# A change to a kernel

A Trainium2 kernel in raw Bass. Each change is traced through the code before it is run; then its result is given, and at the end why.

## The inputs

From the reference program:

~~~python
D_MODEL = 1024
BATCH = 1
SEQ = 1024
DEPTH = 1
DEC_BATCH = 1
DEC_SEQ = 32
PAST_LEN = 1024
CHUNK = 64
N_META = 16
HEAD_DIM = 64
FOX_HEADS = 8
SB_HEADS = 8
FOX_WIDTH = FOX_HEADS * HEAD_DIM
SB_WIDTH = SB_HEADS * HEAD_DIM
Q_BLOCK = 128
NORM_EPS = 1e-6
MASK_VALUE = -1e30
PEER_HEADS = 8
PEER_N_KEYS = 128
PEER_N_EXPERTS = PEER_N_KEYS * PEER_N_KEYS
PEER_DK = 256
PEER_HALF = PEER_DK // 2
PEER_TOPK = 16
PEER_BLOCK = 256
IN_SIZES = (FOX_WIDTH, FOX_WIDTH, FOX_WIDTH, FOX_HEADS, SB_WIDTH, SB_WIDTH, SB_WIDTH, D_MODEL, D_MODEL)
IN_WIDTH = sum(IN_SIZES)
SPLIT_POINTS = tuple(int(s) for s in np.cumsum(IN_SIZES)[:-1])
kernel_name = "gated_fox_stickbreak_peer_stream_step"
_drawn_inputs = setup_inputs
def setup_inputs(seed: int = 0) -> dict:
    key = jax.random.key(seed)
    ks = jax.random.split(key, 24)
    nrm = lambda k, shape, s=1.0: jax.random.normal(k, shape, jnp.float32) * s
    cache_len = N_META + PAST_LEN
    return {
        "x_prompt": nrm(ks[0], (BATCH, SEQ, D_MODEL)),
        "x_sample": nrm(ks[1], (DEC_BATCH, DEC_SEQ, D_MODEL)),
        "cache_fox_k": nrm(ks[2], (DEPTH, DEC_BATCH, cache_len, FOX_HEADS, HEAD_DIM)),
        "cache_fox_v": nrm(ks[3], (DEPTH, DEC_BATCH, cache_len, FOX_HEADS, HEAD_DIM)),
        "cache_fox_logf": jax.nn.log_sigmoid(2.0 + nrm(ks[4], (DEPTH, DEC_BATCH, cache_len, FOX_HEADS), 0.5)),
        "cache_sb_k": nrm(ks[5], (DEPTH, DEC_BATCH, cache_len, SB_HEADS, HEAD_DIM)),
        "cache_sb_v": nrm(ks[6], (DEPTH, DEC_BATCH, cache_len, SB_HEADS, HEAD_DIM)),
        "meta_tokens": nrm(ks[7], (N_META, D_MODEL)),
        "norm_mix": 1.0 + nrm(ks[8], (DEPTH, D_MODEL), 0.02),
        "w_in": nrm(ks[9], (DEPTH, D_MODEL, IN_WIDTH), D_MODEL ** -0.5),
        "b_forget": 2.0 + nrm(ks[10], (DEPTH, FOX_HEADS), 0.1),
        "fox_q_norm": 1.0 + nrm(ks[11], (DEPTH, HEAD_DIM), 0.02),
        "fox_k_norm": 1.0 + nrm(ks[12], (DEPTH, HEAD_DIM), 0.02),
        "w_o_fox": nrm(ks[13], (DEPTH, FOX_WIDTH, D_MODEL), FOX_WIDTH ** -0.5),
        "w_o_sb": nrm(ks[14], (DEPTH, SB_WIDTH, D_MODEL), SB_WIDTH ** -0.5),
        "w_out": nrm(ks[15], (DEPTH, D_MODEL, D_MODEL), D_MODEL ** -0.5),
        "norm_ffn": 1.0 + nrm(ks[16], (DEPTH, D_MODEL), 0.02),
        "w_peer_q": nrm(ks[17], (DEPTH, D_MODEL, PEER_HEADS * PEER_DK), D_MODEL ** -0.5),
        "peer_sub_keys_1": nrm(ks[18], (DEPTH, PEER_N_KEYS, PEER_HALF), PEER_HALF ** -0.5),
        "peer_sub_keys_2": nrm(ks[19], (DEPTH, PEER_N_KEYS, PEER_HALF), PEER_HALF ** -0.5),
        "expert_u": nrm(ks[20], (DEPTH, PEER_N_EXPERTS, D_MODEL), D_MODEL ** -0.5),
        "expert_v": nrm(ks[21], (DEPTH, PEER_N_EXPERTS, D_MODEL), PEER_HEADS ** -0.5),
    }
def setup_inputs(seed=0):
    import zlib
    import numpy as np
    out = dict(_drawn_inputs(seed))
    spreads = {}
    factors = {'cache_fox_logf': 74.27,
     'norm_mix': 2.693,
     'fox_q_norm': 5.33,
     'fox_k_norm': 3.129,
     'norm_ffn': 4.852}
    for name, (base, spread) in spreads.items():
        noise = np.random.default_rng([zlib.crc32(name.encode()), seed]).standard_normal(out[name].shape)
        drawn = base * np.exp(spread * noise) if base else spread * noise
        out[name] = __import__('jax').numpy.asarray(drawn.astype(out[name].dtype))
    for name, factor in factors.items():
        out[name] = (out[name] * factor).astype(out[name].dtype)
    return out
~~~

## The kernel

This version passes the check below. Parts that the changes do not touch are left out, as marked.

~~~python
from contextlib import ExitStack
import concourse.bass as bass
from concourse import mybir
F32 = mybir.dt.float32
F32R = mybir.dt.float32r
BF16 = mybir.dt.bfloat16
U32 = mybir.dt.uint32
ALU = mybir.AluOpType
ACT = mybir.ActivationFunctionType
AX = mybir.AxisListType
P = 128
D = 1024
KD = D // P
HEADS = 8
DH = 64
# ... lines 16 to 18 left out
NS = 32
# ... lines 20 to 24 left out
SAMPLES = TILES - 1
EPS = 1e-6
MASK = -1e30
KINDS = 2
BANK = 512
# ... lines 30 to 32 left out
PAIRS = HEADS // 2
PW = 2 * DH
LOT = 4
NU = 10
ND = 4
# ... lines 38 to 45 left out
def first_row(t):
    return t * P
def query_rows(t):
    return P if t != SAMPLES else NS
# ... lines 50 to 63 left out
    def __init__(self, eng, sem, base=0):
        self.eng, self.sem, self.base, self.n = eng, sem, base, 0
# ... lines 66 to 70 left out
COLS = 10
NT = 4
SCRATCH = ("q_fox", "k_fox", None, "q_sb", "k_sb")
NEW = [(0, 1, SAMPLES), (2, 3, 4), (5, 6, 7), (), ()]
ABREAST = 3
SHARE = {"project": 1.4, "attend": 0.8, "outputs": 0.7, "y": 1.3, "merged": 0.7, "h": 1.3, "norm": 0.7, "turned": 0.7,
# ... lines 77 to 80 left out
class Projections:
    def __init__(self):
        self.staged, self.normed, self.turned = {}, {}, {}
# ... lines 84 to 87 left out
        for g, tiles in enumerate(NEW):
            for c in range(COLS):
                for ti, t in enumerate(tiles):
                    staged += 1
                    self.staged[g, c, ti] = staged
                    slot = self.slot(g, c, ti)
# ... lines 94 to 111 left out
    def slot(self, g, c, ti):
# ... lines 113 to 124 left out
def turn_groups(t):
    blocks = key_blocks(t)
    return [blocks[i:i + 4] for i in range(0, len(blocks), 4)]
class Plan:
    def __init__(self):
        self.units, self.pairs, self.cks = [], [], []
# ... lines 131 to 145 left out
        self.kind_no = [kinds[:n].count(kinds[n]) for n in range(len(kinds))]
# ... lines 147 to 166 left out
        for i, (g, sub, hp) in enumerate(self.pairs):
            total[i % 2] += 16 * (12 if sub[0] == SAMPLES else 8)
            self.pair_loaded.append(total[i % 2])
        self.tiles = [sum(subs, ()) for subs in WAVES]
        self.lots, self.kind_of = {}, {}
        for g in range(1, len(WAVES)):
            steps = [(("project", g, c), "project", SHARE["project"] * len(NEW[g]) / 2) for c in range(COLS if NEW[g] else 0)]
            steps += [(("attend", g, s), "attend", SHARE["attend"]) for s in range(self.end[g] - self.first[g])]
            steps += [(("merge", g, s), name[0], SHARE[name[0]]) for s, name in enumerate(merge_steps(self.tiles[g]))]
            first = self.tiles[g - 1][0] * LOTS
            count = self.tiles[g][0] * LOTS - first - (0 if g < len(WAVES) - 1 else LEFT)
            total, done = sum(w for _, _, w in steps), 0
            for step, kind, w in steps:
# ... lines 180 to 185 left out
    def on_dve(self, k):
        j = k
        kind = self.kind_of.get(k // LOT)
        if kind in ON_VECTOR:
# ... lines 190 to 196 stand in the diff
        steps.append(("queries", h, ready[0] if ready else None))
        picks = picks[len(ready):]
    steps += [("halves", x) for x in picks]
    return steps + [("experts", ti, part) for ti in range(len(tiles)) for part in range(EXPERT_PARTS)]
# ... lines 201 to 206 left out
def stream(nc, io, dram, keep, consts):
    plan = Plan()
    proj = Projections()
    cq = keep["cq"]
    ident, ident_b, masks, iota16 = consts["ident"], consts["ident_b"], consts["masks"], consts["iota16"]
# ... lines 212 to 214 left out
    with ExitStack() as ctx:
        sb = lambda n, s, d=F32: ctx.enter_context(nc.sbuf_tensor(n, s, d))
        sem = lambda n: ctx.enter_context(nc.semaphore(n))
# ... lines 218 to 221 left out
        rows_u = sb("rows_u", [P, 4, NK], U32)
        gw = sb("gw", [P, 4, NK])
        dots = [sb(f"dots{i}", [P, LOT]) for i in range(2)]
        gel = [sb(f"gel{i}", [P, LOT]) for i in range(2)]
# ... lines 226 to 232 stand in the diff
        sel = sb("sel", [P, NS])
        stat = sb("stat", [P, 2, 4])
        st = sb("st", [P, 4])
        ones = sb("ones", [P, 1])
        g_mix = sb("g_mix", [P, KD])
        gam = sb("gam", [P, 2, DH])
# ... lines 239 to 260 left out
        vt = [[vt0[k], carve(10, PW)] for k in range(KINDS)]
# ... lines 262 to 265 left out
        probt = [carve(10, P) for _ in range(2)]
# ... lines 267 to 270 left out
        ot = carve(KD, 2 * P)
# ... lines 272 to 296 left out
        assert at[0] <= gates_at + 2 * KINDS * D
        at[0] = gates_at + 2 * KINDS * D + KD * 2 * P
# ... lines 299 to 302 left out
        assert at[0] <= ARENA - KINDS * (KS + 10 * PW + 2 * P)
        tst += [xh[0][:, 0:BANK]]
        ct = xh[1][0:HEADS, 0:1 + 3 * P]
        xr = xh + [arena[:, ARENA - D:ARENA]]
        ls, cs = carve(KS)[0:HEADS], carve(KS)[0:HEADS]
# ... lines 308 to 314 stand in the diff
        xt_in, xg_ready = sem("xt_in"), sem("xg_ready")
        xr_in = [sem(f"xr_in{i}") for i in range(ABREAST)]
        rows_sq, ms_ready, rt_ready, rstd_ready = sem("rows_sq"), sem("ms_ready"), sem("rt_ready"), sem("rstd_ready")
        proj_ready, staged = sem("proj_ready"), sem("staged")
# ... lines 319 to 325 left out
        c_ready, cq_ready, cq_out = sem("c_ready"), sem("cq_ready"), sem("cq_out")
        sk_in = sem("sk_in")
        pair_in = [sem(f"pair_in{i}") for i in range(2)]
        ck_in = [sem(f"ck_in{i}") for i in range(3)]
# ... lines 330 to 336 stand in the diff
        x_in = [sem(f"x_in_m{i}") for i in range(2)]
# ... lines 338 to 344 stand in the diff
        h_sq, h_ms, h_rt, h_rs = sem("h_sq"), sem("h_ms"), sem("h_rt"), sem("h_rs")
        h_normed, nr_ready = sem("h_normed"), sem("nr_ready")
        h_stored = sem("h_stored")
# ... lines 348 to 382 left out
        def wait_chunk_used(eng, n):
# ... lines 384 to 398 left out
            elif c < 4:
                eng.wait_ge(y_ready, 2 * first + (c // 2 + 1) * nt)
            else:
                eng.wait_ge(h_ready, 2 * first + (c // 2 - 1) * nt)
        with nc.Block() as block:
            @block.sync
            def _(sp):
                def load_pair(i):
                    g, sub, hp = plan.pairs[i]
# ... lines 408 to 457 left out
                def load_rows(g):
# ... lines 459 to 466 left out
                    for ti, t in enumerate(NEW[g]):
                        r = rows_of(t)
                        sp.dma_start(xr[ti][0:r], io["x"][first_row(t):first_row(t) + r, :]).then_inc(xr_in[ti], 16)
# ... lines 470 to 480 left out
                def project(g):
                    if not g:
                        sp.dma_start(g_mix[:], io["norm_mix"]).then_inc(small_in, 16)
                        sp.dma_start(gam[:, 0, :], io["fox_q_norm"].partition_broadcast(P)).then_inc(small_in, 16)
                        sp.dma_start(gam[:, 1, :], io["fox_k_norm"].partition_broadcast(P)).then_inc(small_in, 16)
                        sp.dma_start(bf[:], io["b_forget"].partition_broadcast(P)).then_inc(small_in, 16)
                        sp.dma_start(wff[:], io["w_ff"].rearrange("(k p) n -> p k n", p=P)).then_inc(small_in, 16)
                        sp.dma_start(ls[:, 0:PAST], io["cache_logf_t"]).then_inc(small_in, 16)
# ... lines 489 to 494 left out
                    sp.dma_start(xt_third[:, :, 0:rows_of(t)],
                                 io["x_t"][:, first_row(t):first_row(t) + rows_of(t)].rearrange("(k p) n -> p k n", p=P)).then_inc(xt_in, 16)
                    if not g:
                        for i, name in enumerate(("sub_keys_1_t", "sub_keys_2_t")):
                            sp.dma_start(skt[:, i, :], io[name]).then_inc(sk_in, 16)
                    for c in range(COLS):
# ... lines 501 to 505 left out
                        if c == 7 and g:
                            for i in range(NT):
                                sp.wait_ge(t_stored[i], proj.all_t[g][i])
                            for ti in range(len(NEW[g])):
                                sp.wait_ge(s_stored[proj.slot(g, 4, ti)], proj.s_stored[g, 4, ti])
                                sp.wait_ge(s_stored[proj.slot(g, 5, ti)], proj.s_stored[g, 5, ti])
# ... lines 512 to 519 left out
                for g, tiles in enumerate(plan.tiles):
# ... lines 521 to 525 left out
                    for i, pair in enumerate(plan.pairs):
                        if pair[0] == g:
# ... lines 528 to 530 left out
                            load_ck(2 * i + 1)
                    sp.wait_ge(o_out, plan.end[g])
                    for c in range(NW):
                        load_chunk(g, c)
# ... lines 535 to 546 stand in the diff
                    for ti, t in enumerate(tiles):
                        r = query_rows(t)
                        sp.wait_ge(h_added, 2 * tiles[0] + len(tiles) + ti + 1)
                        sp.dma_start(dram["h"][first_row(t):first_row(t) + r, :], xh[ti][0:r]).then_inc(h_stored, 16)
# ... lines 551 to 555 left out
            def _(pool):
# ... lines 557 to 572 left out
                def load_tile(t):
# ... lines 574 to 580 left out
                    pool.dma_start(held[t % 2][0:r], dram["h"][first_row(t):first_row(t) + r, :]).then_inc(h_in, 16)
# ... lines 582 to 595 left out
            def _(pe):
                def scores(n):
                    g, pair, cki, hp, hh, t, ti, tj, k = plan.units[n]
                    r, w = query_rows(t), keys_of(t)
                    diag_at = w - r
                    half = slice(hh * DH, (hh + 1) * DH)
                    pe.wait_ge(pair_in[pair % 2], plan.pair_loaded[pair])
                    for m, c0, c1 in plan.pieces[n]:
# ... lines 604 to 607 left out
                        mm = nc.tensor.matmul(pb[0:r, m % 3, 0:c1 - c0], qt[k][pair % 2][half, tj * P:tj * P + r],
                                              kt[k][pair % 2][half, c0:c1], start=True, stop=not masked)
                        if masked:
                            m0 = max(diag_at, c0)
                            mm = nc.tensor.matmul(pb[0:r, m % 3, m0 - c0:c1 - c0], ident_b[:, 0:r],
                                                  masks[:, k, m0 - diag_at:c1 - diag_at], start=False, stop=True)
                        mm.then_inc(scored, 1)
                def turn(n, group):
                    g, pair, cki, hp, hh, t, ti, tj, k = plan.units[n]
                    r = query_rows(t)
                    i, blocks = plan.turns[n][group]
                    if group == 0:
                        pe.wait_ge(probs, n + 1)
                    if i >= 2:
                        pe.wait_ge(turned_out, i - 1)
                    for j, (slot, c0, w) in enumerate(blocks):
                        mm = nc.tensor.transpose(pb[0:w, 3 + i % 2, j * P:j * P + r], prob[k][plan.kind_no[n] % 2][0:r, c0:c0 + w],
                                                 ident[0:r, 0:r])
                    mm.then_inc(turned, 1)
                def values(n):
                    g, pair, cki, hp, hh, t, ti, tj, k = plan.units[n]
                    r = query_rows(t)
                    pe.wait_ge(turned_out, plan.turns[n][-1][0] + 1)
                    if n:
# ... lines 632 to 640 stand in the diff
                    for k in range(b * LOT, (b + 1) * LOT):
                        if plan.on_dve(k):
                            continue
                        n = pe_slots[k]
# ... lines 645 to 649 left out
                        for c in range(2):
                            mm = nc.tensor.matmul(pv[:, c * BANK:(c + 1) * BANK], diag[n % ND][:],
                                                  uv[k % NU][:, 1, c * BANK:(c + 1) * BANK], start=n == first, stop=n == last)
                        mm.then_inc(valued, 1)
                def fold():
                    pe.wait_ge(sel_made, 1)
                    pe.wait_ge(closed, 1)
                    for c in range(2):
                        mm = nc.tensor.matmul(pv[0:NS, c * BANK:(c + 1) * BANK], sel[:], held[SAMPLES % 2][:, c * BANK:(c + 1) * BANK],
                                              start=True, stop=True)
                    mm.then_inc(folded, 1)
# ... lines 661 to 664 left out
                def attend(g):
                    n0, units = plan.first[g], plan.end[g] - plan.first[g]
                    for s in range(-2, units + 2):
                        if 2 <= s:
                            values(n0 + s - 2)
                        turns = len(plan.turns[n0 + s - 1]) if 0 < s <= units else 0
                        for i in range(turns):
                            turn(n0 + s - 1, i)
                        if s + 2 < units:
                            scores(n0 + s + 2)
                        if 0 <= s < units:
                            beside(("attend", g, s))
                def merge(g):
                    tiles = plan.tiles[g]
# ... lines 679 to 696 stand in the diff
                            for ti, t in enumerate(tiles):
                                r = query_rows(t)
# ... lines 699 to 705 stand in the diff
                            if k == 0:
                                mm.then_inc(chunk_used, 1)
                    def turn_merged():
                        for ti, t in enumerate(tiles):
                            r = query_rows(t)
                            pe.wait_ge(merged, 2 * tiles[0] + nt + ti + 1)
                            if ti:
                                pe.wait_ge(mt_out, t)
                            for f in range(KD):
                                mm = nc.tensor.transpose(pturn[:, f, 0:r], gate[ti][0:r, 0, f * P:(f + 1) * P], ident[0:r, 0:r])
                            mm.then_inc(m_turned, 1)
                    def project_merged(c):
                        pe.wait_ge(mt_out, tiles[-1] + 1)
                        for half in range(2):
                            n = chunk(4 + c * 2 + half)
                            pe.wait_ge(chunk_in[n % NW], 16 * (n // NW + 1))
                            for ti, t in enumerate(tiles):
                                r = query_rows(t)
                                for f in range(4):
                                    mm = nc.tensor.matmul(pb[0:r, ti * 2 + c, :], mt[:, half * 4 + f, ti * P:ti * P + r],
                                                          wring[n % NW][:, f * BANK:(f + 1) * BANK],
                                                          start=half == 0 and f == 0, stop=half == 1 and f == 3)
                                if half:
                                    mm.then_inc(h_ready, 1)
                            if half == 0:
                                mm.then_inc(chunk_used, 1)
                    def turn_normed():
                        for ti, t in enumerate(tiles):
# ... lines 734 to 737 left out
                            for f in range(KD):
                                mm = nc.tensor.transpose(pturn[:, f, 0:r], nr[t % 3][0:r, f * P:(f + 1) * P], ident[0:r, 0:r])
                            mm.then_inc(n_turned, 1)
                    def queries(h):
# ... lines 742 to 747 left out
                        for half in range(2):
                            for f in range(KD):
                                mm = nc.tensor.matmul(pb[:, 4 + h % 2, half * 2 * P:half * 2 * P + width],
                                                      wring[n % NW][:, (f * 2 + half) * P:(f * 2 + half + 1) * P], n2t[:, f, 0:width],
                                                      start=f == 0, stop=f == KD - 1)
                        mm.then_inc(q_ready, 1)
                    def scores_of(h):
                        pe.wait_ge(q_out, wave_heads(g) + h + 1)
                        for ti, t in enumerate(tiles):
                            r = query_rows(t)
# ... lines 758 to 760 left out
                            for half in range(2):
                                mm = nc.tensor.matmul(pb[0:r, i % 4, (h % 2 * 2 + half) * P:(h % 2 * 2 + half + 1) * P],
                                                      qh[h % 2][:, half, ti * P:ti * P + r], skt[:, half, :], start=True, stop=True)
                            if h % 2:
                                mm.then_inc(s_ready, 1)
# ... lines 766 to 774 stand in the diff
                        elif step[0] == "h":
                            project_merged(step[1])
                        elif step[0] == "turned":
                            turn_normed()
                        elif step[0] == "queries":
# ... lines 780 to 786 left out
                def project(g):
                    tiles = NEW[g]
                    def forget():
                        for ti, t in enumerate(tiles):
                            for k in range(KD):
                                mm = nc.tensor.matmul(pf[0:rows_of(t), ti * HEADS:(ti + 1) * HEADS], x_turned(ti, k, rows_of(t)),
                                                      wff[:, k, :], start=k == 0, stop=k == KD - 1)
                        mm.then_inc(ff_ready, 1)
                    def column_half(c, half):
# ... lines 796 to 798 left out
                        for ti, t in enumerate(tiles):
# ... lines 800 to 802 left out
                            for f in range(4):
                                mm = nc.tensor.matmul(pb[0:r, proj.bank(g, c, ti), :], x_turned(ti, half * 4 + f, r), w[:, f, :],
                                                      start=half == 0 and f == 0, stop=half == 1 and f == 3)
                            if half:
                                mm.then_inc(proj_ready, 1)
                        if half == 0:
                            mm.then_inc(chunk_used, 1)
                    def turn_column(c, ti):
# ... lines 811 to 817 left out
                        for f in range(4):
                            mm = nc.tensor.transpose(pt[:, f * P:f * P + r], stage[proj.slot(g, c, ti)][0:r, f * P:(f + 1) * P], ident[0:r, 0:r])
                        mm.then_inc(col_turned, 1)
                    def turn_logs():
                        pe.wait_ge(logf_ready, g + 1)
                        for ti, t in enumerate(tiles):
                            r = rows_of(t)
                            mm = nc.tensor.transpose(pf[0:HEADS, ti * P:ti * P + r], logf[0:r, ti, :], ident[0:r, 0:r])
                        mm.then_inc(lt_ready, 1)
                    def turn_sums():
                        pe.wait_ge(c_ready, g + 2)
                        at = 1 if g else 1 + META
                        for ti, t in enumerate(tiles):
                            src = ct[:, at + ti * P:at + (ti + 1) * P] if t != SAMPLES else cs[:, PAST:KS]
                            mm = nc.tensor.transpose(pf[0:query_rows(t), ti * HEADS:(ti + 1) * HEADS], src, ident[0:HEADS, 0:HEADS])
                        mm.then_inc(cq_ready, 1)
# ... lines 834 to 869 left out
            def _(act):
                step = Chain(act, act_step)
                def magnitudes(n):
                    g, pair, cki, hp, hh, t, ti, tj, k = plan.units[n]
# ... lines 874 to 876 left out
                    if i >= 2:
                        before = plan.unit_of[1, i - 2]
                        act.wait_ge(turned, plan.turns[before][-1][0] + 1)
                        act.wait_ge(exponent, i - 1)
                    z, mag = prob[1][i % 2], low[i % 2]
                    for m, c0, c1 in plan.pieces[n]:
                        act.wait_ge(scored, m + 1)
                        nc.scalar.activation(z[0:r, c0:c1], pb[0:r, m % 3, 0:c1 - c0], ACT.Copy)
                        nc.scalar.activation(mag[0:r, c0:c1], pb[0:r, m % 3, 0:c1 - c0], ACT.Abs).then_inc(piece_taken[1], 1)
                    act.wait_ge(piece_taken[1], plan.taken[plan.pieces[n][-1][0]][1])
                    step(nc.scalar.activation(mag[0:r, 0:w], mag[0:r, 0:w], ACT.Exp, scale=-1.0))
                    nc.scalar.activation(mag[0:r, 0:w], mag[0:r, 0:w], ACT.Ln, bias=1.0).then_inc(magnitude, 1)
                def probabilities(n):
                    g, pair, cki, hp, hh, t, ti, tj, k = plan.units[n]
                    r, w, i = query_rows(t), keys_of(t), plan.kind_no[n]
# ... lines 892 to 899 stand in the diff
                def turn_out(n):
                    r = query_rows(plan.units[n][5])
                    if n >= 2:
                        act.wait_ge(summed_up, n - 1)
                    for i, blocks in plan.turns[n]:
                        act.wait_ge(turned, i + 1)
                        whole = [slot for slot, c0, w in blocks if w == P]
                        copies = [(j, slot, w) for j, (slot, c0, w) in enumerate(blocks) if w < P]
                        src = pb[:, 3 + i % 2, :].rearrange("p (j q) -> p j q", q=P)
                        if whole:
                            ins = nc.scalar.activation(probt[n % 2][:, whole[0]:whole[-1] + 1, 0:r], src[:, 0:len(whole), 0:r], ACT.Copy)
                        for j, slot, w in copies:
                            ins = nc.scalar.activation(probt[n % 2][0:w, slot, 0:r], src[0:w, j, 0:r], ACT.Copy)
                        ins.then_inc(turned_out, 1)
# ... lines 914 to 924 stand in the diff
                        if plan.on_dve(k):
                            continue
                        n = pe_slots[k]
                        if n >= ND:
                            act.wait_ge(valued, n - ND + 1)
                        nc.scalar.activation(diag[n % ND][:], ident[:], ACT.Copy,
                                             scale=wgt[b % 2][:, k % LOT:k % LOT + 1]).then_inc(diag_made, 1)
# ... lines 932 to 945 left out
                def attend(g):
                    n0, units = plan.first[g], plan.end[g] - plan.first[g]
                    nc.scalar.preload_act_table_set("natural_log_exp_and_others")
                    for s in range(-2, units + 2):
                        inside = 0 <= s < units
                        if 0 <= s + 1 < units:
                            magnitudes(n0 + s + 1)
                        if inside:
                            ahead(("attend", g, s))
                        if 0 < s <= units:
                            turn_out(n0 + s - 1)
                        if inside:
                            probabilities(n0 + s)
                        if s >= 2:
                            take_output(n0 + s - 2)
                        if inside:
                            behind(("attend", g, s))
                            if plan.lots.get(("attend", g, s), ()):
                                nc.scalar.preload_act_table_set("natural_log_exp_and_others")
# ... lines 965 to 975 stand in the diff
                            act.wait_ge(m_turned, t + 1)
                            nc.scalar.activation(mt[:, :, ti * P:ti * P + r], pturn[:, :, 0:r], ACT.Copy).then_inc(mt_out, 1)
                    def norm():
                        for ti, t in enumerate(tiles):
                            r = query_rows(t)
# ... lines 981 to 984 left out
                            nc.scalar.activation(row, xh[ti][0:r], ACT.Square, accum_out=st[0:r, 0:1]).then_inc(h_sq, 1)
# ... lines 986 to 988 left out
                            nc.scalar.activation(row, xh[ti][0:r], ACT.Copy, scale=st[0:r, 3:4]).then_inc(h_normed, 1)
                    def take_normed():
                        for ti, t in enumerate(tiles):
                            r = query_rows(t)
                            act.wait_ge(n_turned, t + 1)
                            nc.scalar.activation(n2t[:, :, ti * P:ti * P + r], pturn[:, :, 0:r], ACT.Copy).then_inc(n2_out, 1)
                    def take_queries(h):
                        act.wait_ge(q_ready, wave_heads(g) + h + 1)
                        if h >= 2 and h % 2 == 0:
                            act.wait_ge(s_made, g * PAIRS + h // 2)
                        if h >= 2 and h % 2:
                            act.wait_ge(s_ready, banks_before(g) + h // 2 * len(tiles))
                        nc.scalar.activation(qh[h % 2][:, :, 0:width], pb[:, 4 + h % 2, :].rearrange("p (a q) -> p a q", a=2)[:, :, 0:width],
# ... lines 1002 to 1010 stand in the diff
                        elif step[0] == "turned":
                            take_normed()
                        elif step[0] == "queries":
                            take_queries(step[1])
                        elif step[0] == "experts" and step[2] == EXPERT_PARTS - 2:
                            t = tiles[step[1]]
                            r = query_rows(t)
                            act.wait_ge(shifted, t + 1)
                            nc.scalar.activation(ex[0:r], ex[0:r], ACT.Exp).then_inc(expd, 1)
                        behind(("merge", g, s))
                def project(g):
                    tiles = NEW[g]
                    def turn_out_column(c, ti):
                        n, r = proj.turned[g, c, ti], rows_of(tiles[ti])
# ... lines 1025 to 1027 left out
                        nc.scalar.activation(tst[n % NT].rearrange("p (g t) -> p g t", g=4)[:, :, 0:r],
                                             pt.rearrange("p (g t) -> p g t", g=4)[:, :, 0:r], ACT.Copy,
                                             scale=DH ** -0.5 if c in (0, 3) else 1.0).then_inc(col_turned_out, 1)
                    def store_column(c):
                        for ti, t in enumerate(tiles):
                            r, sem = rows_of(t), s_stored[proj.slot(g, c, ti)]
                            row = stage[proj.slot(g, c, ti)]
                            if c == 1:
                                act.wait_ge(normed, proj.normed[g, c, ti])
                                store_rows(act, (io["fk_p"], io["fk_s"]), row, t, sem)
# ... lines 1038 to 1041 left out
                            elif c >= 6:
                                act.wait_ge(staged, proj.staged[g, c, ti])
                                act.dma_start(dram["gates"][first_row(t):first_row(t) + r, (c - 6) * BANK:(c - 5) * BANK], row[0:r]).then_inc(sem, 16)
# ... lines 1045 to 1051 left out
                    def take_column(c, ti):
                        r, slot = rows_of(tiles[ti]), proj.slot(g, c, ti)
                        act.wait_ge(proj_ready, proj.staged[g, c, ti])
                        if c >= 2:
                            if c - 2 in QK:
                                act.wait_ge(col_turned, proj.turned[g, c - 2, ti] + 1)
                            if proj.s_stored[g, c - 2, ti]:
                                act.wait_ge(s_stored[slot], proj.s_stored[g, c - 2, ti])
                        nc.scalar.activation(stage[slot][0:r], pb[0:r, proj.bank(g, c, ti), :], ACT.Sigmoid if c >= 6 else ACT.Copy,
                                             scale=rstd[0:r, ti:ti + 1]).then_inc(staged, 1)
# ... lines 1062 to 1066 left out
                    def logs():
                        act.wait_ge(ff_mag, tiles_to(g + 1))
                        for ti, t in enumerate(tiles):
                            r = rows_of(t)
                            step(nc.scalar.activation(ffa[0:r, ti], ffa[0:r, ti], ACT.Exp, scale=-1.0))
                            nc.scalar.activation(ffa[0:r, ti], ffa[0:r, ti], ACT.Ln, bias=1.0).then_inc(ff_log, 1)
                    def take_logs():
                        act.wait_ge(lt_ready, g + 1)
                        if g:
                            n = len(tiles) * P
                            nc.scalar.activation(lt[:, 1:1 + n], pf[0:HEADS, 0:n], ACT.Copy).then_inc(lt_out, 1)
                        else:
                            nc.scalar.activation(lt[:, 1 + META:1 + META + 2 * P], pf[0:HEADS, 0:2 * P], ACT.Copy).then_inc(lt_out, 1)
                            nc.scalar.activation(ls[:, PAST:KS], pf[0:HEADS, 2 * P:2 * P + NS], ACT.Copy).then_inc(lt_out, 1)
                            nc.scalar.activation(lt[:, 1:1 + META], pf[0:HEADS, 2 * P + NS:2 * P + LAST], ACT.Copy).then_inc(lt_out, 1)
                    if g:
                        act.wait_ge(named, plan.tiles[g][0])
                    for ti, t in enumerate(tiles):
                        r = rows_of(t)
                        act.wait_ge(xr_in[ti], 16 * (g + 1))
                        nc.scalar.activation(xr[ti][0:r], xr[ti][0:r], ACT.Square, accum_out=ss[0:r, ti:ti + 1]).then_inc(rows_sq, 1)
# ... lines 1088 to 1124 left out
            def _(dve):
                step = Chain(dve, dve_step)
                count = [0]
                def mark(ins):
# ... lines 1129 to 1141 stand in the diff
                    p = prob[k][i % 2]
                    if k == 0:
                        dve.wait_ge(ck_in[cki % 3], 16 * (cki // 3 + 1))
                        if i >= 2:
                            dve.wait_ge(turned, plan.turns[plan.unit_of[0, i - 2]][-1][0] + 1)
                        for m, c0, c1 in plan.pieces[n]:
                            dve.wait_ge(scored, m + 1)
                            nc.vector.scalar_tensor_tensor(out=p[0:r, c0:c1], in0=ck[cki % 3][0:r, c0:c1], scalar=cq[0:r, t, h:h + 1],
                                                           in1=pb[0:r, m % 3, 0:c1 - c0], op0=ALU.subtract,
                                                           op1=ALU.subtract).then_inc(piece_taken[0], 1)
                        dve.wait_ge(piece_taken[0], plan.taken[plan.pieces[n][-1][0]][1])
                        nc.vector.tensor_reduce(stat[0:r, i % 2, 0:1], p[0:r, 0:w], AX.X, ALU.min).then_inc(minimum, 1)
# ... lines 1154 to 1160 left out
                def dot(b):
                    row = normed_row(tile_of(b * LOT))
                    for k in range(b * LOT, (b + 1) * LOT):
                        dve.wait_ge(uv_in[k % NU], 16 * (k // NU + 1))
                        u = uv[k % NU][:, 0, :]
                        nc.vector.tensor_tensor_reduce(out=u, in0=u, in1=row[:], scale=1.0, scalar=0.0, op0=ALU.mult, op1=ALU.add,
                                                       accum_out=dots[b % 2][:, k % LOT:k % LOT + 1]).then_inc(dotted, 1)
# ... lines 1168 to 1198 left out
                    for b in plan.lots.get(step, ()):
                        dot(b)
                        weigh(b)
                def attend(g):
# ... lines 1203 to 1210 stand in the diff
                            lots(("attend", g, s))
                def top16(values, scores, left, index):
                    rows = range(len(values))
# ... lines 1214 to 1286 left out
                def merge(g):
# ... lines 1288 to 1309 left out
                    def norm():
# ... lines 1311 to 1426 left out
def constants(nc, consts):
    with ExitStack() as ctx:
        made = ctx.enter_context(nc.semaphore("made"))
        with nc.Block() as block:
            @block.gpsimd
            def _(pool):
                step = Chain(pool, made)
                ident, ident_b, masks = consts["ident"], consts["ident_b"], consts["masks"]
# ... lines 1435 to 1444 left out
def build(nc, io):
# ... lines 1446 to 1451 left out
    with ExitStack() as ctx:
        def sb(group, n, s, d=F32):
            group[n] = ctx.enter_context(nc.sbuf_tensor(n, s, d))
        sb(consts, "ident", [P, P])
# ... lines 1456 to 1470 left out
def kernel(**inputs):
# ... lines 1472 to 1479 left out
    blocks = lambda m, w: m.reshape(m.shape[0] // P, P, m.shape[1] // w, w)
# ... lines 1481 to 1497 left out
    io = {n: nc.dram_tensor(n, list(v.shape), mybir.dt.from_np(v.dtype), kind="ExternalInput").ap() for n, v in arrays.items()}
    for n, shape, _ in OUTPUTS:
        io[n] = nc.dram_tensor(f"out_{n}", list(shape), F32, kind="ExternalOutput").ap()
# ... lines 1501 to 1503 left out
~~~

## The check

Each version is built for the chip and then run in the instruction-level simulator with its race detector on. The run must end, and the outputs must be finite and agree with the reference within bounds. A version can fail by a data race, a semaphore race, a deadlock, NaN or inf, wrong values, a read of memory that it has not written, or a refusal by the build. The simulator fills memory that was never written with NaN and refuses most reads of bytes that still belong to an earlier tile. The race detector takes semaphore waits and drains, with what follows from them, as order. Queue order serves between TensorE's matmuls and transposes, except in the row-tile case below; on another engine it does not order a compute instruction's write after an earlier compute instruction's read, whatever the distance. It also counts as data races, when nothing orders them, two engines on one PSUM bank and 32-partition quadrant, reads included; two matmuls from different row tiles of one tiling mode into one bank and quadrant; and two Pool instructions in which different Q7 cores both read or both write the same 16 partitions, the cores being counted from each operand's start partition. A wait on an engine's compute instruction covers its earlier compute instructions. Most reads of SBUF or PSUM bytes last written under another tensor's name are refused, padding included.

## Change 1, to the kernel above

~~~diff
--- before.py
+++ after.py
@@ -190,7 +190,7 @@
             return j % LOT < ON_VECTOR[kind]
         return j % LOT == 0 or (j % LOT == 1 and j // LOT % 2 == 1)
 def merge_steps(tiles):
-    steps = [("outputs",), ("y", 0), ("y", 1), ("merged",), ("h", 0), ("h", 1), ("norm",), ("turned",)]
+    steps = [("y", 0), ("y", 1), ("merged",), ("h", 0), ("h", 1), ("norm",), ("turned",)]
     picks = [(hp, ti) for hp in range(PAIRS) for ti in range(len(tiles))]
     for h in range(HEADS):
         ready = [x for x in picks[:1] if x[0] < h // 2]
@@ -226,7 +226,8 @@
         wgt = [sb(f"wgt{i}", [P, LOT]) for i in range(2)]
         skt = sb("skt", [P, 2, NK])
         o_rows = [sb(f"o{i}", [P, KINDS, WID]) for i in range(2)]
-        o = [[o_rows[i][:, k, :] for i in range(2)] for k in range(KINDS)]
+        o = [o_rows[i][:, 0, :] for i in range(2)]
+        o_t = [[o_rows[i][:, k, :].rearrange("p (f q) -> p f q", f=PAIRS) for i in range(2)] for k in range(KINDS)]
         xh = [o_rows[i][:].rearrange("p k n -> p (k n)") for i in range(2)]
         rows_pk = sb("rows_pk", [P, NK // 4], U32)
         gw_pk = sb("gw_pk", [P, NK // 4])
@@ -308,7 +309,7 @@
         assert at[0] <= ARENA - D
         pv = ctx.enter_context(nc.psum_tensor("pv", [P, D], F32))
         pb = ctx.enter_context(nc.psum_tensor("pb", [P, 6, BANK], F32))
-        po = pb[:, 5, 0:DH]
+        po = pb[:, 5, 0:P]
         pt, pf = pb[:, 4, :], pb[:, 5, :]
         pturn = pb[:, 4:6, :].rearrange("p a (b n) -> p (a b) n", n=P)
         small_in = sem("small_in")
@@ -330,7 +331,7 @@
         scored = sem("scored")
         piece_taken = [sem(f"piece_taken{k}") for k in range(KINDS)]
         minimum, magnitude, exponent = sem("minimum"), sem("magnitude"), sem("exponent")
-        probs, inverted = sem("probs"), sem("inverted")
+        probs = sem("probs")
         turned, turned_out = sem("turned_b"), sem("turned_b_out")
         summed_up, o_out = sem("summed_up"), sem("o_out")
         gates_in = [sem(f"gates_in{i}") for i in range(2)]
@@ -338,7 +339,6 @@
         g_in = sem("g_in")
         chunk_in = [sem(f"chunk_in{i}") for i in range(NW)]
         chunk_used = sem("chunk_used")
-        o_turned, ot_out = sem("o_turned"), sem("ot_out")
         y_ready, merged = sem("y_ready"), sem("merged")
         m_turned, mt_out = sem("m_turned"), sem("mt_out")
         h_ready, h_added = sem("h_ready"), sem("h_added")
@@ -535,12 +535,12 @@
                     for ti, t in enumerate(tiles):
                         r = query_rows(t)
                         sp.dma_start(gate[ti][0:r], dram["gates"][first_row(t):first_row(t) + r, :].rearrange("p (k n) -> p k n", k=KINDS)).then_inc(gates_in[ti], 16)
-                    sp.wait_ge(o_turned, tiles[-1] + 1)
-                    for ti, t in enumerate(tiles):
-                        r = query_rows(t)
-                        sp.dma_start(xh[ti][0:r], io["x"][first_row(t):first_row(t) + r, :]).then_inc(x_in[ti], 16)
                     for c in range(NW, 8 + NW):
                         if c == NW + 4:
+                            for ti, t in enumerate(tiles):
+                                r = query_rows(t)
+                                sp.wait_ge(y_ready, 2 * tiles[0] + len(tiles) + ti + 1)
+                                sp.dma_start(xh[ti][0:r], io["x"][first_row(t):first_row(t) + r, :]).then_inc(x_in[ti], 16)
                             sp.wait_ge(merged, 2 * (tiles[-1] + 1))
                             sp.dma_start(g_row, io["norm_ffn"].partition_broadcast(P)).then_inc(g_in, 16)
                         load_chunk(g, c)
@@ -632,9 +632,8 @@
                         pe.wait_ge(o_out, n)
                     blocks = key_blocks(t)
                     for j, (slot, c0, w) in enumerate(blocks):
-                        mm = nc.tensor.matmul(po[0:r], probt[n % 2][0:w, slot, 0:r],
-                                              vt[k][pair % 2][0:w, slot, hh * DH:(hh + 1) * DH],
-                                              start=j == 0, stop=j == len(blocks) - 1)
+                        mm = nc.tensor.matmul(po[hh * DH:(hh + 1) * DH, 0:r], vt[k][pair % 2][0:w, slot, hh * DH:(hh + 1) * DH],
+                                              probt[n % 2][0:w, slot, 0:r], start=j == 0, stop=j == len(blocks) - 1)
                     mm.then_inc(summed_up, 1)
                 def background(b):
                     t = tile_of(b * LOT)
@@ -679,18 +678,8 @@
                     nt = len(tiles)
                     width = sum(query_rows(t) for t in tiles)
                     chunk = lambda c: chunk_no(g, 2 * COLS + c)
-                    def turn_outputs():
+                    def project_outputs(c):
                         pe.wait_ge(o_out, plan.end[g])
-                        for ti, t in enumerate(tiles):
-                            r = query_rows(t)
-                            if ti:
-                                pe.wait_ge(ot_out, t)
-                            for k in range(KINDS):
-                                for f in range(4):
-                                    mm = nc.tensor.transpose(pturn[:, k * 4 + f, 0:r], o[k][ti][0:r, f * P:(f + 1) * P], ident[0:r, 0:r])
-                            mm.then_inc(o_turned, 1)
-                    def project_outputs(c):
-                        pe.wait_ge(ot_out, tiles[-1] + 1)
                         for k in range(KINDS):
                             n = chunk(c * 2 + k)
                             pe.wait_ge(chunk_in[n % NW], 16 * (n // NW + 1))
@@ -699,7 +688,7 @@
                                 if c and k == 0:
                                     pe.wait_ge(merged, 2 * tiles[0] + ti + 1)
                                 for f in range(4):
-                                    mm = nc.tensor.matmul(pb[0:r, ti * 2 + k, :], ot[:, k * 4 + f, ti * P:ti * P + r],
+                                    mm = nc.tensor.matmul(pb[0:r, ti * 2 + k, :], o_t[k][ti][:, f, 0:r],
                                                           wring[n % NW][:, f * BANK:(f + 1) * BANK], start=f == 0, stop=f == 3)
                                 if k:
                                     mm.then_inc(y_ready, 1)
@@ -766,9 +755,7 @@
                         if h % 2 == 0:
                             mm.then_inc(s_made, 1)
                     for s, step in enumerate(merge_steps(tiles)):
-                        if step[0] == "outputs":
-                            turn_outputs()
-                        elif step[0] == "y":
+                        if step[0] == "y":
                             project_outputs(step[1])
                         elif step[0] == "merged":
                             turn_merged()
@@ -892,8 +879,10 @@
                     p = prob[k][i % 2][0:r, 0:w]
                     if k == 0:
                         act.wait_ge(minimum, i + 1)
-                        nc.scalar.activation(p, p, ACT.Exp, scale=-1.0, bias=stat[0:r, i % 2, 0:1],
-                                             accum_out=stat[0:r, i % 2, 1:2]).then_inc(probs, 1)
+                        step(nc.scalar.activation(p, p, ACT.Exp, scale=-1.0, bias=stat[0:r, i % 2, 0:1], accum_out=stat[0:r, i % 2, 1:2]))
+                        step(nc.scalar.activation(stat[0:r, i % 2, 1:2], stat[0:r, i % 2, 1:2], ACT.Ln))
+                        step(nc.scalar.activation(stat[0:r, i % 2, 2:3], stat[0:r, i % 2, 1:2], ACT.Exp, scale=-1.0))
+                        nc.scalar.activation(p, p, ACT.Copy, scale=stat[0:r, i % 2, 2:3]).then_inc(probs, 1)
                     else:
                         act.wait_ge(exponent, i + 1)
                         nc.scalar.activation(p, p, ACT.Exp).then_inc(probs, 1)
@@ -914,11 +903,9 @@
                 def take_output(n):
                     g, pair, cki, hp, hh, t, ti, tj, k = plan.units[n]
                     r, i, h = query_rows(t), plan.kind_no[n], hp * 2 + hh
-                    if k == 0:
-                        act.wait_ge(inverted, i + 1)
                     act.wait_ge(summed_up, n + 1)
-                    nc.scalar.activation(o[k][ti][0:r, h * DH:(h + 1) * DH], po[0:r], ACT.Copy,
-                                         scale=1.0 if k else stat[0:r, i % 2, 2:3]).then_inc(o_out, 1)
+                    half = slice(hh * DH, (hh + 1) * DH)
+                    nc.scalar.activation(o_t[k][ti][half, hp, 0:r], po[half, 0:r], ACT.Copy).then_inc(o_out, 1)
                 def diagonals(b):
                     act.wait_ge(weighted, b + 1)
                     for k in range(b * LOT, (b + 1) * LOT):
@@ -965,11 +952,6 @@
                 def merge(g):
                     tiles = plan.tiles[g]
                     width = sum(query_rows(t) for t in tiles)
-                    def take_outputs():
-                        for ti, t in enumerate(tiles):
-                            r = query_rows(t)
-                            act.wait_ge(o_turned, t + 1)
-                            nc.scalar.activation(ot[:, :, ti * P:ti * P + r], pturn[:, :, 0:r], ACT.Copy).then_inc(ot_out, 1)
                     def take_merged():
                         for ti, t in enumerate(tiles):
                             r = query_rows(t)
@@ -1002,9 +984,7 @@
                                              ACT.Copy).then_inc(q_out, 1)
                     for s, step in enumerate(merge_steps(tiles)):
                         ahead(("merge", g, s))
-                        if step[0] == "outputs":
-                            take_outputs()
-                        elif step[0] == "merged":
+                        if step[0] == "merged":
                             take_merged()
                         elif step[0] == "norm":
                             norm()
@@ -1129,13 +1109,6 @@
                     ins.then_inc(picked, 1)
                     count[0] += 1
                     return count[0]
-                def invert(n):
-                    g, pair, cki, hp, hh, t, ti, tj, k = plan.units[n]
-                    if k:
-                        return
-                    r, i = query_rows(t), plan.kind_no[n]
-                    dve.wait_ge(probs, n + 1)
-                    nc.vector.reciprocal(stat[0:r, i % 2, 2:3], stat[0:r, i % 2, 1:2]).then_inc(inverted, 1)
                 def exponents(n):
                     g, pair, cki, hp, hh, t, ti, tj, k = plan.units[n]
                     r, w, i, h = query_rows(t), keys_of(t), plan.kind_no[n], hp * 2 + hh
@@ -1203,8 +1176,6 @@
                     n0, units = plan.first[g], plan.end[g] - plan.first[g]
                     for s in range(-2, units + 2):
                         inside = 0 <= s < units
-                        if 0 < s <= units:
-                            invert(n0 + s - 1)
                         if 0 <= s + 1 < units:
                             exponents(n0 + s + 1)
                         if inside:
~~~

### Trace

1. The hunks in order.
- `merge_steps` drops `("outputs",)`, so every merge step index falls by one.
- `o` becomes two views. `o_t[k][i]` views the same `o_rows[i]` as [128, 4, 128].
- `po` widens from 64 to 128 columns of bank 5 of `pb`.
- Semaphores `inverted`, `o_turned` and `ot_out` go.
- SP loads of `xh[ti]` move to `c == NW + 4`, behind a `y_ready` wait.
- `values` swaps its operands and writes `po[hh * DH:(hh + 1) * DH, 0:r]`.
- `turn_outputs` goes. `project_outputs` waits on `o_out` and takes `o_t` as stationary.
- `probabilities` (k=0) normalises `p` on ScalarE through Ln, Exp and Copy, using `stat` columns 1 and 2.
- `take_output` copies `po[half, 0:r]` into `o_t[k][ti][half, hp, 0:r]`.
- `take_outputs` on ScalarE and `invert` on VectorE go.

2. Does the swapped matmul compute the right thing? The stationary is `vt[...][0:w, slot, hh*64:(hh+1)*64]`, with K=w and M=64. The moving operand is `probt[n % 2][0:w, slot, 0:r]`, with N=r. The output is [64, r], the sum over keys of V[key,d]·P[key,q], the head's output already transposed. For hh=0 it lands on partitions 0-63, for hh=1 on 64-127, both legal column-tile starts. K starts at partition 0 for every block, short blocks included, so one group never mixes row positions. N is at most 128 fp32 in bank 5. Both operands were already matched in the old matmul.

3. Layout of `o_t`. Head h = 2·hp+hh, feature d, goes to partition hh·64+d at f=hp. The weights expect feature f·128+p, which is hp·128+hh·64+d = h·64+d. The removed transposes of `o[k][ti][0:r, f * P:(f + 1) * P]` gave the same order. `WID` is unprinted, but old head slices ran to 8·64=512 and `xh` holds 1024 columns in two kinds, so 512 = 4·128 fits. With r=32, columns 0:32 are written on both halves for all four hp, and the matmul reads `[:, f, 0:r]`, exactly those. Nothing unwritten is read.

4. Is the dtype of `o_t` legal beside `wring`? The old stationary was `ot`, a carve of the arena. `o_rows` is F32. The lists `xr = xh + [arena[...]]` put both in the same role, SP loading them from `io["x"]`; that DMA cannot cast, so the arena is 32-bit like `o_rows`. The carve body is left out, but nothing printed gives `ot` another dtype.

5. Has-written bits and bank 5. Unit n+1 starts with `start=j == 0`, clearing only the two quadrants it writes. It waits `pe.wait_ge(o_out, n)` on its own index, so ScalarE has finished reading the previous unit. For n=5: `o_out` ≥ 5 means units 0-4 are evacuated. ScalarE waits `summed_up, n + 1` before reading. Turns use banks 3 and 4, scores banks 0-2. No two engines meet in bank 5.

6. The new softmax chain. Exp with `accum_out` to column 1, step, Ln in place, step, Exp(-x) to column 2, step, then Copy with that scale. The same `step` already separates a dependent Exp and Ln in `magnitudes`, so it waits for completion. Each same-engine read-after-write here is therefore behind a semaphore, which the Trainium skill's warning on a ScalarE accumulator used as the next scale requires. The subtracted minimum makes the largest term 1, so the sum lies between 1 and about 1100; Ln is finite and the final scale is 1/sum. Masked entries give exp(-1e30)=0. The Trainium skill's table page puts exp and ln together in `natural_log_exp_and_others`, the set preloaded here; errors of a few hundred ULP are about 1e-5.

7. Reuse of `stat`. Fox unit i=2 reuses slot 0.
- Column 2 was read as a scale by unit 0's Copy. Unit 2 writes column 2 only after `step` on its first Exp, and that wait covers earlier ScalarE instructions.
- Column 1 was last read by unit 0's third activation, itself stepped.
- Column 0 is written by VectorE after `dve.wait_ge(turned, ...)` for unit i-2. PE turned only after `pe.wait_ge(probs, n + 1)`, which follows the Copy and so the Exp that read the bias.

`p` itself is protected by the same `turned` wait, and `probs` now rises on the Copy, so PE transposes normalised values.

8. What went with `invert`? VectorE lost `dve.wait_ge(probs, n + 1)`. Did anything lean on it? The printed k=0 path has its own `ck_in`, `turned` and `scored` waits. The k=1 path is left out, but ScalarE's `magnitudes` waits `turned` and `exponent` before overwriting `z` and `mag`, and the old `invert` returned at once for k=1. Expert lots also run in merge steps, where no `invert` ran, so their own waits must hold there. ScalarE lost the `inverted` wait; `minimum` still ties it to VectorE. `load_ck`'s waits are left out.

9. The first y matmuls write banks 0-3. Formerly `ot_out` preceded them, now `pe.wait_ge(o_out, plan.end[g])`. All outputs taken implies all `probs`, which implies every `minimum` and `exponent`, so VectorE and ScalarE have read banks 0-2. Bank 3's turn data was copied before `turned_out`, earlier on ScalarE than the last `take_output`. The same wait orders the `o_t` writes before PE reads and frees banks 4-5 for `turn_merged`.

10. May the x load overwrite `o_rows` while PE still reads it? `y_ready` rises at k=1 once per tile and c. With tiles (2,3): base 4; c=0 gives 5, 6; c=1 gives 7, 8. SP waits 2·2+2+0+1=7 for `xh[0]` and 8 for `xh[1]`. Value 7 comes after tile 2's last read of `o_t[1][0]`, and MATMULs complete in order. A single-tile wave at 8: 16+1+0+1=18, the final count. Both match the increments.

11. Does the moved load close a cycle? Before `c == NW + 4` SP loads NW..NW+3, replacing chunks 0-3. The last replacement already waits on `y_ready` for all of c=1 (`(c // 2 + 1) * nt` at c=3), so the new waits add nothing. PE's c=1 needs `merged` for c=0. VectorE's merge body is left out; `h_ready` and `h_added` come later, and x is the residual of that stage. The printed lines show no need for x before `merged`.

12. Next wave's `o_t` write over `xh` being stored: both forms write the same tensor from the same `take_output`, but with r=32 the new form touches partitions up to 127. A DMA's full count covers all of its partitions, and old full tiles needed that order too. `tst`'s slice of `xh[0]` and `ct` in `xh[1]` are finished by the stores and `cq` transposes; `summed_up` follows `pair_in` for the turned data. Some of those waits are left out.

13. Step indices: the plan, PE and ScalarE all enumerate `merge_steps`, so lot keys shift together. `SHARE["outputs"]` is merely unused. No printed line uses `o` or a deleted semaphore any more; whether a left-out line does cannot be seen.

14. Weighing: no fault was found. The riskiest new access is the x DMA into `xh[ti]` over `o_t`, closed by `sp.wait_ge(y_ready, 2 * tiles[0] + len(tiles) + ti + 1)`. Next is the scale read from `stat` column 2, closed by `step`. What remains is an order that left-out VectorE code might have drawn from `invert`. The forecast is a pass.

Verdict before the run: it passes the check (chance of passing: 85 in 100).

### Result

The version passed the check. It also gave the right result on a Trainium2 chip.

## Why change 1 passed

A near version failed with a data race:

~~~text
PsumBankConflict: PSUM bank conflict (core 0): Activation READ(pb) and the earlier PE WRITE(pb) both use PSUM bank 7, partitions 0-31, and nothing orders them: the earlier instruction is PE instruction #335 and engine Activation is only synchronized with PE instructions through #332.
Prior Instruction I-5514 :  PE Matmult wait:S[turned_b_out]>=2 out=[dt.float32@pb_set+2688:[[3072, 64], [1, 128]]] in=[dt.float32@arena_set+16144:[[22640, 128], [1, 128]], dt.float32@arena_set+20848:[[22640, 128], [1, 64]]] start_tensor_calc=True stop_tensor_calc=False tile_size=(128, 64) tile_position=(0, 0) 
[cut]
~~~

From that version to this one:

~~~diff
--- before.py
+++ after.py
@@ -310,5 +310,5 @@
         pv = ctx.enter_context(nc.psum_tensor("pv", [P, D], F32))
         pb = ctx.enter_context(nc.psum_tensor("pb", [P, 6, BANK], F32))
-        po = pb[:, 5, 0:2 * P].rearrange("p (i q) -> p i q", i=2)
+        po = pb[:, 5, 0:P]
         pt, pf = pb[:, 4, :], pb[:, 5, :]
         pturn = pb[:, 4:6, :].rearrange("p a (b n) -> p (a b) n", n=P)
@@ -629,9 +629,9 @@
                     r = query_rows(t)
                     pe.wait_ge(turned_out, plan.turns[n][-1][0] + 1)
-                    if n >= 2:
-                        pe.wait_ge(o_out, n - 1)
+                    if n:
+                        pe.wait_ge(o_out, n)
                     blocks = key_blocks(t)
                     for j, (slot, c0, w) in enumerate(blocks):
-                        mm = nc.tensor.matmul(po[hh * DH:(hh + 1) * DH, n % 2, 0:r], vt[k][pair % 2][0:w, slot, hh * DH:(hh + 1) * DH],
+                        mm = nc.tensor.matmul(po[hh * DH:(hh + 1) * DH, 0:r], vt[k][pair % 2][0:w, slot, hh * DH:(hh + 1) * DH],
                                               probt[n % 2][0:w, slot, 0:r], start=j == 0, stop=j == len(blocks) - 1)
                     mm.then_inc(summed_up, 1)
@@ -906,5 +906,5 @@
                     act.wait_ge(summed_up, n + 1)
                     half = slice(hh * DH, (hh + 1) * DH)
-                    nc.scalar.activation(o_t[k][ti][half, hp, 0:r], po[half, n % 2, 0:r], ACT.Copy).then_inc(o_out, 1)
+                    nc.scalar.activation(o_t[k][ti][half, hp, 0:r], po[half, 0:r], ACT.Copy).then_inc(o_out, 1)
                 def diagonals(b):
                     act.wait_ge(weighted, b + 1)
~~~

The easiest place to break is `po`, one PSUM bank that PE fills in `values(n)` and ScalarE empties in `take_output(n)`. `pb[:, 5, 0:P]` is bank 7, since `pv` takes two banks. The swapped matmul writes 64 partitions of it and ScalarE reads the same half. `pe.wait_ge(o_out, n)` lets unit n start only after all n earlier outputs are taken, and `act.wait_ge(summed_up, n + 1)` orders each read after its writes.

The near version gave `po` two column slots in that bank and waited only `if n >= 2`, on `o_out` ≥ n - 1. Its message names a PE write at offset 2688 = 5·512 + 128, the odd slot, behind `turned_b_out` ≥ 2. Every unit has at least one turn group, so an odd unit with that wait is unit 1, which had no `o_out` wait. The Activation read is likely `take_output(0)`, on columns 0 to 127. Separate columns do not help. The deciding rule, in the message and in the Trainium skill's PSUM page alike, goes by bank and 32-partition quadrant, reads included. The page also reports such collisions as a hardware error on trn2.

The other new risks are closed as well: `step` orders the ScalarE normalisation, and the `y_ready` wait holds the x load behind the last `o_t` reads.

The trace in hindsight. Step 5 decided it: it found that `pe.wait_ge(o_out, n)` keeps PE out of bank 5 of `pb` until ScalarE has read the previous unit. That is the wait which the near version weakened. Recounted: step 10's thresholds 7 and 8 for tiles (2,3) and 18 for a single tile 8 match the increments, and step 11's wait at c=3 equals the later of the new waits. Steps 8, 11, 12 and 13 rested partly on left-out lines: VectorE orders once drawn from `invert`, the merge body, the stores before `xh` is reused, and any remaining use of removed names. The pass settles those doubts for the checker, and the chip run gave the right result.

To carry over. When a matmul output in PSUM is reshaped or double-buffered, check that its slots lie in different banks or quadrants. If they share a bank and a quadrant, PE's write of the next output and the other engine's read of the previous one must be ordered, here by PE's wait for that read, even where the columns are disjoint.
